# A change to a kernel

A Trainium2 kernel in Tile. Each change is traced through the code before it is run; then its result is given, and at the end why.

## The inputs

From the reference program:

~~~python
D_MODEL = 1024
BATCH = 1
SEQ = 512
DEPTH = 2
GRID_W = 64
N_MEM = 256
HEAD_DIM = 64
NA_HEADS = 6
NA_KH = 8
NA_KW = 16
DIL_PAIRS = ((128, 1), (512, 4), (2048, 16))
DIL_HEADS_PER_GROUP = 2
DIL_HEADS = 6
MEM_HEADS = 4
D_A = 384
D_B = 384
D_B_OUT = 128
D_M = 256
N_BRANCH = 3
D_IN = 3 * D_A + 3 * D_B + D_M + N_BRANCH * D_MODEL
D_FF = 2816
CONV_W = 3
Q_BLOCK = 128
RMS_EPS = 1e-6
NEG_INF = -1e30
kernel_name = 'hybrid_na_dilated_mem_encoder'
_drawn_inputs = setup_inputs
def setup_inputs(seed: int = 0) -> dict:
    key = jax.random.key(seed)
    ks = jax.random.split(key, 20)
    f32 = jnp.float32
    def nrm(k, shape, scale):
        return jax.random.normal(k, shape, f32) * scale
    def gain(k, shape):
        return 1.0 + 0.05 * jax.random.normal(k, shape, f32)
    return {
        'x': nrm(ks[0], (BATCH, SEQ, D_MODEL), 1.0),
        'mem': nrm(ks[1], (BATCH, N_MEM, D_MODEL), 1.0),
        'mem_norm_g': gain(ks[2], (D_MODEL,)),
        'g_pre_mix': gain(ks[3], (DEPTH, D_MODEL)),
        'w_in': nrm(ks[4], (DEPTH, D_MODEL, D_IN), D_MODEL ** -0.5),
        'rpb_na': nrm(ks[5], (DEPTH, NA_HEADS, 2 * NA_KH - 1, 2 * NA_KW - 1), 0.5),
        'w_mem_kv': nrm(ks[6], (DEPTH, D_MODEL, 2 * D_M), D_MODEL ** -0.5),
        'b_gate': nrm(ks[7], (DEPTH, N_BRANCH, D_MODEL), 0.1),
        'w_br_a': nrm(ks[8], (DEPTH, D_A, D_MODEL), D_A ** -0.5),
        'w_br_b': nrm(ks[9], (DEPTH, D_B_OUT, D_MODEL), D_B_OUT ** -0.5),
        'w_br_m': nrm(ks[10], (DEPTH, D_M, D_MODEL), D_M ** -0.5),
        'w_out': nrm(ks[11], (DEPTH, D_MODEL, D_MODEL), D_MODEL ** -0.5),
        'g_post_mix': gain(ks[12], (DEPTH, D_MODEL)),
        'g_pre_ffn': gain(ks[13], (DEPTH, D_MODEL)),
        'w_up': nrm(ks[14], (DEPTH, D_MODEL, 2 * D_FF), D_MODEL ** -0.5),
        'conv_w': nrm(ks[15], (DEPTH, CONV_W, 2 * D_FF), CONV_W ** -0.5),
        'conv_b': nrm(ks[16], (DEPTH, 2 * D_FF), 0.02),
        'w_down': nrm(ks[17], (DEPTH, D_FF, D_MODEL), D_FF ** -0.5),
        'g_post_ffn': gain(ks[18], (DEPTH, D_MODEL)),
    }
def setup_inputs(seed=0):
    import zlib
    import numpy as np
    out = dict(_drawn_inputs(seed))
    spreads = {}
    factors = {}
    for name, (base, spread) in spreads.items():
        noise = np.random.default_rng([zlib.crc32(name.encode()), seed]).standard_normal(out[name].shape)
        drawn = base * np.exp(spread * noise) if base else spread * noise
        out[name] = __import__('jax').numpy.asarray(drawn.astype(out[name].dtype))
    for name, factor in factors.items():
        out[name] = (out[name] * factor).astype(out[name].dtype)
    return out
~~~

## The kernel

This version passes the check below. Parts that the changes do not touch are left out, as marked.

~~~python
import heapq
import concourse.bass as bass
import concourse.tile as tile
from concourse import mybir
from concourse._compat import with_exitstack
F32 = mybir.dt.float32
F32R = mybir.dt.float32r
AF = mybir.ActivationFunctionType
ALU = mybir.AluOpType
AX = mybir.AxisListType
D_MODEL = 1024
SEQ = 512
GRID_W = 64
N_MEM = 256
NA_HEADS = 6
MEM_HEADS = 4
D_FF = 2816
KD = D_MODEL // 128
NIN = 44
NFF = D_FF // 128
RMS_EPS = 1e-6
# ... lines 22 to 39 stand in the diff
        self.clk, self.seq = 0.0, 0
        self.jobs, self.waiting, self.flags = [], [], set()
        self.prev, self.busy = None, False
    def pe(self, inst, cost):
        ins = inst.ins
        if self.prev is not None:
            self.tc.add_manual_dep(ins, self.prev.name, ORDER, reason="issue order")
        self.prev = ins
        self.clk += cost
    def spawn(self, gen, delay=0.0):
        self.seq += 1
        heapq.heappush(self.jobs, (self.clk + delay, self.seq, gen))
    def _step(self):
        due, _, gen = heapq.heappop(self.jobs)
        self.clk = max(self.clk, due)
# ... lines 55 to 59 left out
        if isinstance(got, str):
            if got in self.flags:
                self.spawn(gen)
            else:
                self.waiting.append((got, gen))
# ... lines 65 to 69 left out
    def give(self, flag):
        self.flags.add(flag)
        for f, gen in [w for w in self.waiting if w[0] == flag]:
            self.spawn(gen)
        self.waiting = [w for w in self.waiting if w[0] != flag]
    def need(self, *flags):
        for f in flags:
            while f not in self.flags:
                self._step()
class Counted:
    def __init__(self, engine, wv, fixed, rate):
        self.engine, self.wv, self.fixed, self.rate, self.t = engine, wv, fixed, rate, 0.0
    def __getattr__(self, name):
        op = getattr(self.engine, name)
        def issue(*args, **kw):
            out = kw["out"] if "out" in kw else args[0]
            n = 1
            for d in out.shape[1:]:
                n *= d
            self.t = max(self.t, self.wv.clk) + self.fixed + n * self.rate
            return op(*args, **kw)
        return issue
@with_exitstack
def tile_hybrid_encoder(ctx, tc, xT, memT, memg, vecs, rpb, w_in, w_kv, w_bra, w_brb, w_brm,
                        w_out, w_up, w_down, c_ident, c_mask, c_tab0, c_tab1, out):
    nc = tc.nc
# ... lines 96 to 103 stand in the diff
    ps_s = ctx.enter_context(tc.tile_pool(name="ps_s", bufs=2, space=bass.MemoryType.PSUM))
    ps_t = ctx.enter_context(tc.tile_pool(name="ps_t", bufs=2, space=bass.MemoryType.PSUM))
    ps_o = ctx.enter_context(tc.tile_pool(name="ps_o", bufs=1, space=bass.MemoryType.PSUM))
    uid, last_copy, last_act, crit, last_lo = [0], [None], [None], [None], {}
    wv = Woven(tc)
    def nm(s):
        uid[0] += 1
# ... lines 111 to 118 stand in the diff
        return tp.tile(list(shape), F32, tag="y", name=nm("y"), bufs=8)
    def small(tag, bufs, shape=(128, 256)):
        return tp.tile(list(shape), F32, tag=tag, name=nm(tag), bufs=bufs)
    def smalls(n=2):
        return sp.tile([128, n], F32, tag="st", name=nm("st"))
    def mmbank(shape=(128, 512)):
        return ps_mm.tile(list(shape), F32, tag="mm", name=nm("mm"))
    def sbank(shape=(128, 512)):
        return ps_s.tile(list(shape), F32, tag="s", name=nm("s"))
    def tbank(shape=(128, 512)):
        return ps_t.tile(list(shape), F32, tag="pt", name=nm("pt"))
    def obank(p=64):
        return ps_o.tile([p, 512], F32, tag="o", name=nm("o"))
    def f32(ap):
        return ap.bitcast(F32)
# ... lines 134 to 161 stand in the diff
    tab0 = const.tile([128, 2, 515], F32, name="tab0")
    tab1 = const.tile([128, 2, 256], F32, name="tab1")
    def behind(ins, other):
        if other is not None and ins is not other:
            tc.add_manual_dep(ins, other.name, ORDER, reason="issue order")
# ... lines 167 to 175 stand in the diff
            split(raw, hi, lo, eng)
            behind(last_copy[0], after)
            return [(hi[:, k, :], lo[:, k, :]) for k in range(K)]
        n = 512 // C
        w = []
        for k in range(0, K, n):
            c = min(n, K - k)
            hi, lo = slot(F32R, (128, c, C)), slot(F32R, (128, c, C))
            split(raw[:, k:k + c, :], hi, lo, eng)
            w += [(hi[:, i, :], lo[:, i, :]) for i in range(c)]
        return w
    def mm(ps, a, b, first, last, cost):
# ... lines 188 to 194 stand in the diff
    def transposes(ps, srcs):
        for i, s in enumerate(srcs):
            wv.pe(nc.tensor.transpose(ps[:, 128 * i:128 * i + 128], s, ident), 0.11)
    def linear(ps, w, rhs, cols=FULL, c0=0, k0=0, total=None):
        n = len(w)
        total = total or n
        for k in range(n):
            mm3(ps, [t[:, c0:c0 + 128] for t in w[k]], [t[:, cols] for t in rhs[k0 + k]],
                k0 + k == 0, k0 + k == total - 1, cols.stop - cols.start)
            wv.tick()
    def mm_stacked(ps, q, kh, kl, n):
        cost = n / 2400.0
        mm(ps, q, kh, True, False, cost)
        mm(ps, q, kl, False, True, cost)
    def part(hi, lo, src, scale):
        if scale is None:
            split(src, hi, lo)
# ... lines 212 to 214 left out
    def stack_split(ps, tiles, scale=None, pv=lambda t: t, tv=lambda t: t):
        for t, row in zip(tiles, (0, 64)):
            part(tv(t[row:row + 64]), tv(t[64 - row:128 - row]), pv(ps[row:row + 64]), scale)
    def twice_split(ps, his, los, scale=None, eng=None):
        for hi, lo, row in zip(his, los, (0, 64)):
            own, other = slice(row, row + 64), slice(64 - row, 128 - row)
            part(hi[own], lo[own], ps[own], scale)
            eng.tensor_copy(hi[other], hi[own])
            eng.tensor_copy(lo[other], lo[own])
# ... lines 224 to 226 left out
        ps = tbank()
# ... lines 228 to 231 left out
    def transpose_split(srcs, slot=big):
        ps = tbank()
# ... lines 234 to 237 left out
    def sumsq_add(acc, src, first, slot=None, eng=None):
        if first:
            ACT.activation(acc, src, AF.Square)
        else:
            n = acc.shape[-1]
            sq = slot((128, 256)) if slot else small("sq2", 4) if n == 256 else small("sq", 1, (128, 512))
            ACT.activation(sq, src, AF.Square)
            (eng or V).tensor_add(acc, acc, sq)
    def acctile():
        return small("acc", 2, (128, 512))
    def rstd_job(accs, n, box):
        nb = n // 128
        bank = tbank((128, n + nb))
        pr, pt = bank[:, 0:n], bank[:, n:n + nb]
        for i, a in enumerate(accs):
            for b in range(nb):
                mm(pt[:, b:b + 1], a[:, 128 * b:128 * b + 128], mean, i == 0 and b == 0,
                   i == len(accs) - 1 and b == nb - 1, 0.11)
# ... lines 256 to 308 stand in the diff
        for k in range(KD):
            t = slot(F32R, (128, 2, N_MEM))
            normed(raws[k], mg[:, k:k + 1], box[0], t[:, 0, :], t[:, 1, :])
            hm.append((t[:, 0, :], t[:, 1, :]))
        yield 1.2
        wv.give(f"mem{l}")
    def mem_v_job(l, vT, vm):
        yield 1.2
        pt = sbank((128, 2, 128))
        transposes(pt.rearrange("p a b -> p (a b)"), [vT[:, 128 * j:128 * j + 128] for j in range(2)])
        t = big(F32R, (128, 2, 2, 2, 64))
# ... lines 320 to 329 stand in the diff
                t, u = big(F32R, (128, 2, N_MEM)), big(F32R, (128, 2, N_MEM))
                twice_split(ps, (t[:, 0, :], t[:, 1, :]), (u[:, 0, :], u[:, 1, :]), None, MDUP)
                km.append((t, u))
            else:
                vT = big(F32, (128, 256))
                ACT.copy(vT, ps)
                wv.spawn(mem_v_job(l, vT, vm))
# ... lines 337 to 343 stand in the diff
        n = len(hs)
        ws, pss = grp
        for i in range(0, len(ws), 2):
            for k in range(n):
                rhs = [t[:, half] for t in hs[k]]
                for w, ps in zip(ws[i:i + 2], pss[i:i + 2]):
                    mm3(ps[:, cols or half], w[k], rhs, k == 0, k == n - 1, 256)
                wv.tick()
    def proj(l, m, hs, after=None):
        w = weights(w_in[l, m], KD, 128, after=after)
        ps = mmbank()
        linear(ps, w, hs)
        return ps
    def v_split(srcs):
        ps = tbank((128, 2, 2, 2, 64))
# ... lines 359 to 365 left out
    def mm_values(po, v, p, cols, first, last, n, view=lambda t: t):
        cost = n / 2400.0
        for i in ((1, 0) if last else (0, 1)):
            if i == 0:
                mm(cols(po), v.rearrange("p a b -> p (a b)"), view(p[0]), first, last, cost)
            else:
                mm(cols(po[0:64]), v[:, 0, :], view(p[1]), False, False, cost)
    def out_split(po, hi, lo, view=lambda t: t):
        split(view(po[0:64]), hi, lo)
        V.tensor_add(lo, view(po[64:128]), f32(lo))
    def v_job(vT, vs, flag, transpose=v_split):
        yield ready(LAT_V)
        vs.append(transpose([vT[:, 128 * j:128 * j + 128] for j in range(4)]))
        yield 1.5
        wv.give(flag)
    def softmax_rows(P, S, negmax):
        den = smalls(1)
        ACT.activation(P, S, AF.Exp, bias=negmax, scale=-1.0, accum_out=den)
        V.reciprocal(den, den)
# ... lines 385 to 409 stand in the diff
        return bass.AP(ap.tensor, ap.offset, [list(ap.ap[0]), [16, 2], [64, 8], [1, 16]])
    def a_bias(l, h):
        n01, n2r = ytile((128, 2, 256)), ytile((128, 2, 256))
        raw = n2r[:, 1, :]
        behind(nc.gpsimd.dma_start(out=raw, in_=rpb[l, h]).ins, last_lo.get(G))
        neg = (n01[:, 0, :], n01[:, 1, :], n01[:, 1, :], n2r[:, 0, :])
        for c, n in ((0, neg[0]), (1, neg[1]), (2, neg[3])):
            nc.gpsimd.tensor_sub(n, mask[:, c, :], raw)
        return neg
    def a_head_job(l, h, qkv, neg, oa):
        qs, ks, vs = qkv
        pr, row = h // 2, 64 * (h % 2)
        q, k, kl = qs[pr][h % 2], ks[pr][h % 2], ks[pr][2 + h % 2]
        P = []
        for bp in range(2):
            s = sbank((128, 2, 256))
# ... lines 426 to 438 left out
        c0, c1 = slice(0, 128), slice(128, 256)
        t0 = transpose_split([P[0][:, c0], P[3][:, c1], P[0][:, c1], P[1][:, c0]])
        yield ready(LAT_T2)
        t1 = transpose_split([P[1][:, c1], P[2][:, c0], P[2][:, c1], P[3][:, c0]])
        yield ready(LAT_T)
        po = obank(128)
        four = lambda t: t.rearrange("p (b q) -> p b q", b=4)
        order = ((0, t0, 0, lambda t: four(t)[:, 0:4:3, :]), (2, t1, 0, lambda t: t[:, 128:384]),
                 (1, t0, 256, lambda t: t[:, 0:256]), (3, t1, 256, lambda t: t[:, 256:512]))
        for i, (j, t, off, cols) in enumerate(order):
            mm_values(po, vs[pr][j][h % 2], [u[:, off:off + 256] for u in t], cols, i == 0, i == 3, 256,
                      (lambda u: u.rearrange("p (b q) -> p b q", b=2)) if j == 0 else (lambda u: u))
        if h % 2 == 0:
            oa.append((big(), big()))
        dh, dl = oa[pr]
        out_split(po, a_block(dh[row:row + 64, :]), a_block(dl[row:row + 64, :]),
                  lambda t: four(t).rearrange("p b (i c) -> p b i c", i=8))
        yield 1.5
        wv.give(f"oa{l}.{h}")
    def b_cls(ap):
# ... lines 459 to 490 stand in the diff
        row = 64 * sl
        P, S1 = [], ytile((128, 2, 256))
        for c2 in range(2):
            r = 2 * cp + c2
            rsl = slice(128 * r, 128 * r + 128)
            S = ytile()
            s0 = sbank()
            mm_stacked(s0, qs[0][sl][:, rsl], ks[0][sl], ks[0][2 + sl], 512)
            m0, m1 = smalls(1), smalls(1)
            V.tensor_tensor_reduce(out=S, in0=s0, in1=tab0[:, sl, 3 - r:515 - r],
                                           op0=ALU.add, op1=ALU.min, accum_out=m0, scale=1.0, scalar=3e38)
            s1 = sbank((128, 2, 128))
            for g in (1, 2):
                mm1(s1[:, g - 1, :], qs[g][sl][:, rsl], ks[g][:, rsl], True, True, 128)
            V.tensor_tensor_reduce(out=S1[:, c2, :], in0=s1.rearrange("p a b -> p (a b)"), in1=tab1[:, sl, :],
                                           op0=ALU.add, op1=ALU.min, accum_out=m1, scale=1.0, scalar=3e38)
            V.tensor_tensor(out=m0, in0=m0, in1=m1, op=ALU.min)
# ... lines 508 to 518 left out
        for i in range(3):
            tt.append((transpose_copy if i == 2 else transpose_split)(
                [P[c2][2 * i + a] for a in range(2) for c2 in range(2)]))
            yield ready(LAT_T2) if i < 2 else ready(LAT_T)
        for kt in range(4):
# ... lines 524 to 528 left out
            for g in (1, 2):
                for c2 in range(2):
                    r = 2 * cp + c2
                    vsl = slice(128 * r + row, 128 * r + row + 64)
                    off = 256 * (g - 1) + 128 * c2
                    mm1(po[0:64, 128 * r:128 * r + 128], vs[g][:, vsl], tt[2][:, off:off + 128], False, False, 128)
        if cp == 1:
            dh, dl = ob
# ... lines 537 to 545 stand in the diff
        q, (kh, kl) = qm[pr][h % 2], km[pr]
        P = []
        for qp in range(2):
            s = sbank((128, 2, 256))
            for q2 in range(2):
                qsl = slice(128 * (2 * qp + q2), 128 * (2 * qp + q2) + 128)
                mm_stacked(s[:, q2, :], q[:, qsl], kh[:, h % 2, :], kl[:, h % 2, :], 256)
            m = smalls(2)
            V.tensor_reduce(out=m, in_=s, op=ALU.min, axis=AX.X)
            S = ytile((128, 2, 256))
            for q2 in range(2):
                softmax_rows(S[:, q2, :], s[:, q2, :], m[:, q2:q2 + 1])
                P.append(S[:, q2, :])
            yield LAT_QK if qp == 0 else ready(LAT_SM)
# ... lines 560 to 572 left out
    def attention_job(l, qkva, qkvb, qm, km, vm, oa, ob, om):
        neg = a_bias(l, 0)
        for h in range(NA_HEADS):
            yield f"va{l}.{h // 2}"
            nxt = a_bias(l, h + 1) if h + 1 < NA_HEADS else None
            wv.spawn(a_head_job(l, h, qkva, neg, oa))
            neg = nxt
            yield STEP_A
        for g in range(3):
            yield f"vb{l}.{g}"
        yield f"oa{l}.5"
        ob.append((ktile(), ktile()))
        for sl in range(2):
            po = obank(128)
            for cp in range(2):
                wv.spawn(b_job(l, sl, cp, qkvb, po, ob[0]))
                yield STEP_B
            yield f"ob{l}.{sl}"
        yield f"qm{l}"
# ... lines 592 to 602 stand in the diff
            V.tensor_mul(acc[m], psb, gs)
# ... lines 604 to 653 stand in the diff
            ACT.activation(sqs[k], x[k][:, half], AF.Square)
            if k % 2:
                V.tensor_add(sqs[k], sqs[k], sqs[k - 1])
# ... lines 657 to 780 stand in the diff
    ident = np.eye(128, dtype=f32)
    mask = np.empty((3, 128, 256), f32)
    for n, b in enumerate((0, 1, 3)):
        c = 16 * b + np.arange(16)
        kc = 16 * b - 8 + np.arange(32)
        start = np.clip(c - 8, 0, GRID_W - 16)[:, None]
        ok = (kc[None, :] >= start) & (kc[None, :] < start + 16)
        ok = np.broadcast_to(ok.reshape(1, 16, 2, 1, 16), (8, 16, 2, 8, 16)).reshape(128, 256)
# ... lines 789 to 803 left out
def _layout(inputs):
# ... lines 805 to 807 left out
    def tiles(w, c):
        d, n = w.shape[1:]
        return np.ascontiguousarray(w.reshape(L, d // 128, 128, n // c, c).transpose(0, 3, 2, 1, 4))
    def cols(v):
# ... lines 812 to 816 left out
    vec = np.concatenate([cols(g["g_pre_mix"]), cols(g["g_post_mix"]), cols(g["g_pre_ffn"]), cols(g["g_post_ffn"]),
# ... lines 818 to 823 left out
    a["w_in"] = tiles(g["w_in"], 128)
    a["w_kv"] = tiles(g["w_mem_kv"], 128)
    a["w_bra"] = tiles(g["w_br_a"], 128)
    a["w_brb"] = tiles(g["w_br_b"], 512)
    a["w_brm"] = tiles(g["w_br_m"], 256)
    a["w_out"] = tiles(g["w_out"], 128)
    a["w_up"] = tiles(g["w_up"], 128)
# ... lines 831 to 835 left out
def kernel(**inputs):
# ... lines 837 to 844 left out
    for name in _INS:
        a = laid[name]
        arrays[f"in_{name}_dram"] = a
        args.append(nc.dram_tensor(f"in_{name}_dram", a.shape, _mybir.dt.from_np(a.dtype), kind="ExternalInput").ap())
    args.append(nc.dram_tensor("out_0_dram", (128, KD, SEQ), F32, kind="ExternalOutput").ap())
# ... lines 850 to 854 left out
~~~

## The check

Each version is built for the chip and then run in the instruction-level simulator with its race detector on. The run must end, and the outputs must be finite and agree with the reference within bounds. A version can fail by a data race, a semaphore race, a deadlock, NaN or inf, wrong values, a read of memory that it has not written, or a refusal by the build. The simulator fills memory that was never written with NaN and refuses most reads of bytes that still belong to an earlier tile. Tile gives a tile its slot at its first write; tiles of one tag take their slots in the order in which the code first writes them, while other ready work may be reordered; a deadlock over slots is found when the kernel is built. The race detector takes semaphore waits and drains, with what follows from them, as order. Queue order serves between TensorE's matmuls and transposes, except in the row-tile case below; on another engine it does not order a compute instruction's write after an earlier compute instruction's read, whatever the distance. It also counts as data races, when nothing orders them, two engines on one PSUM bank and 32-partition quadrant, reads included; two matmuls from different row tiles of one tiling mode into one bank and quadrant; and two Pool instructions in which different Q7 cores both read or both write the same 16 partitions, the cores being counted from each operand's start partition. A wait on an engine's compute instruction covers its earlier compute instructions. Most reads of SBUF or PSUM bytes last written under another tensor's name are refused, padding included.

## Change 1, to the kernel above

~~~diff
--- before.py
+++ after.py
@@ -22,18 +22,14 @@
 BIG = 1e30
 HALVES = (slice(0, 256), slice(256, 512))
 FULL = slice(0, 512)
-FIRST = (0, 3, 6, 1, 4, 7)
+LEAD_IN, LEAD_UP = (0, 3, 6, 1), (0, 22, 1, 23)
 ORDER = mybir.DependencyInfo(mybir.DependencyClass.NoSync, mybir.DependencyReason.DATA)
 V_PRE, V_POST, V_PREF, V_POSTF, V_BG, V_CW, V_CB = 0, 8, 16, 24, 32, 56, 188
 V_N = 232
 LAT_QK, LAT_SM, LAT_T, LAT_V, LAT_T2 = 1.0, 4.5, 1.5, 2.0, 0.6
 STEP_A, STEP_B, STEP_M = 9.0, 9.0, 5.5
-SQG, LOG, GEN, KVE = {0: (), 1: ()}, {0: (), 1: ()}, 'GGVGVG', 'VVGG'
-SD1 = 4.0
 MARGIN = 0.3
-SB = True
 TAILG = (0, 2, 4, 6)
-KVD, GWD, NG, LAT1 = 7.3, 1.0, 2, 12.0
 class Woven:
     def __init__(self, tc):
         self.tc, self.nc = tc, tc.nc
@@ -96,8 +92,7 @@
     depth = w_in.shape[0]
     const = ctx.enter_context(tc.tile_pool(name="const", bufs=1))
     wp = ctx.enter_context(tc.tile_pool(name="wp", bufs=3))
-    mp = ctx.enter_context(tc.tile_pool(name="mp", bufs=32))
-    hp = ctx.enter_context(tc.tile_pool(name="hp", bufs=16))
+    mp = ctx.enter_context(tc.tile_pool(name="mp", bufs=48))
     tp = ctx.enter_context(tc.tile_pool(name="tp", bufs=2))
     sp = ctx.enter_context(tc.tile_pool(name="sp", bufs=12))
     ps_mm = ctx.enter_context(tc.tile_pool(name="ps_mm", bufs=3, space=bass.MemoryType.PSUM))
@@ -111,8 +106,6 @@
         return f"{s}_{uid[0]}"
     def big(dt=F32R, shape=(128, 512)):
         return mp.tile(list(shape), dt, tag="m", name=nm("m"))
-    def htile(dt=F32R, shape=(128, 512)):
-        return hp.tile(list(shape), dt, tag="h", name=nm("h"))
     def ktile(dt=F32R, shape=(128, 512)):
         return tp.tile(list(shape), dt, tag="ka", name=nm("ka"), bufs=12)
     def ytile(shape=(128, 512)):
@@ -134,28 +127,24 @@
     G = nc.gpsimd
     ACT, V = Counted(nc.scalar, wv, 0.1, 0.8e-3), Counted(nc.vector, wv, 0.065, 1.05e-3)
     DUP, MDUP = G, G
-    MSQ = G
     def ready(least):
         return max(least, max(ACT.t, V.t) - wv.clk + MARGIN)
     xs = [const.tile([128, 4, 512], F32, name=f"x{i}") for i in range(2)]
     x = [xs[k // 4][:, k % 4, :] for k in range(KD)]
-    def load_x(half):
-        for k in range(0, KD, 2):
+    vec = const.tile([128, depth, V_N], F32, name="vec")
+    nc.scalar.dma_start(out=vec, in_=vecs)
+    def load_x(half, ks=range(0, KD, 2)):
+        for k in ks:
             nc.sync.dma_start(out=xs[k // 4][:, k % 4:k % 4 + 2, half], in_=xT[:, k:k + 2, half])
-    load_x(HALVES[0])
     eps = const.tile([128, 1], F32, name="eps")
     nc.gpsimd.memset(eps, RMS_EPS)
     ACT.activation(smalls(1), eps, AF.Sqrt)
     mean = const.tile([128, 1], F32, name="mean")
     nc.gpsimd.memset(mean, 1.0 / D_MODEL)
-    ones = const.tile([128, 128], F32, name="ones")
-    nc.gpsimd.memset(ones, 1.0)
     zero = const.tile([128, 8], F32, name="zero")
     nc.gpsimd.memset(zero, 0.0)
     ident = const.tile([128, 128], F32, name="ident")
     nc.gpsimd.dma_start(out=ident, in_=c_ident)
-    vec = const.tile([128, depth, V_N], F32, name="vec")
-    nc.gpsimd.dma_start(out=vec, in_=vecs)
     mg = const.tile([128, KD], F32, name="mg")
     nc.gpsimd.dma_start(out=mg, in_=memg)
     mask = const.tile([128, 3, 256], F32, name="mask")
@@ -167,9 +156,15 @@
     def split(src, hi, lo, eng=None):
         last_copy[0] = ACT.copy(hi, src).ins
         last_lo[eng or V] = (eng or V).tensor_sub(lo, src, f32(hi)).ins
-    def weights(src, K, C, slot=None, eng=None, after=None):
-        raw = wp.tile([128, K, C], F32, tag="wraw", name=nm("wraw"))
-        nc.sync.dma_start(out=raw, in_=src)
+    def load_w(src, K, C, ks=None, raw=None):
+        if raw is None:
+            raw = wp.tile([128, K, C], F32, tag="wraw", name=nm("wraw"))
+        ks = ks or slice(0, K)
+        nc.sync.dma_start(out=raw[:, ks, :], in_=src[:, ks, :])
+        return raw
+    def weights(src, K, C, slot=None, eng=None, after=None, raw=None):
+        if raw is None:
+            raw = load_w(src, K, C)
         if slot is None:
             hi = wp.tile([128, K, C], F32R, tag="whi", name=nm("whi"), bufs=2)
             lo = wp.tile([128, K, C], F32R, tag="wlo", name=nm("wlo"), bufs=2)
@@ -188,7 +183,7 @@
         wv.pe(nc.tensor.matmul(ps, a, b, start=first, stop=last), cost)
     def mm3(ps, a, b, first, last, n=512):
         (ah, al), (bh, bl) = a, b
-        cost = max(n, 256) / 2400.0
+        cost = (max(n, 256) + 32) / 2400.0
         mm(ps, ah, bh, first, False, cost)
         mm(ps, ah, bl, False, False, cost)
         mm(ps, al, bh, False, last, cost)
@@ -256,53 +251,73 @@
         rs = smalls(nb)
         crit[0] = ACT.activation(rs, pt, AF.Sqrt, bias=eps, scale=1.0).ins
         V.reciprocal(rs, rs)
-        diag = small("h32", 4, (128, n))
+        yield 0.8
         for b in range(nb):
-            V.tensor_scalar_mul(diag[:, 128 * b:128 * b + 128], ident, rs[:, b:b + 1])
-        yield 1.2
-        mm(pr, ones, diag, True, True, n * 4 / 2400.0)
+            one = rs[:, b:b + 1]
+            wide = bass.AP(one.tensor, one.offset, [list(one.ap[0]), [0, 128]])
+            mm(pr[:, 128 * b:128 * b + 128], wide, ident, True, True, 0.22)
         box.append(pr)
     def normed(src, g, rs, hi, lo, eng=None):
-        h32 = small("h32", 4)
+        h32 = small("h32", 3)
         V.scalar_tensor_tensor(out=h32, in0=src, scalar=g, in1=rs, op0=ALU.mult, op1=ALU.mult)
         split(h32, hi, lo, eng)
-    def pre_norm_job(l, goff, acc, hs, i):
+    def raw_split(l, goff, k, cols, h):
+        g = vec[:, l, goff + k:goff + k + 1]
+        ACT.activation(h[0][:, cols], x[k][:, cols], AF.Copy, scale=g)
+        V.scalar_tensor_tensor(out=h[1][:, cols], in0=x[k][:, cols], scalar=g, in1=f32(h[0][:, cols]),
+                               op0=ALU.mult, op1=ALU.subtract)
+    def factor_job(l, goff, accs, i, R):
         half, box = HALVES[i], []
-        yield from rstd_job(acc if isinstance(acc, list) else [acc[:, half]], 256, box)
-        for k in range(KD):
-            normed(x[k][:, half], vec[:, l, goff + k:goff + k + 1], box[0], hs[k][0][:, half], hs[k][1][:, half],
-                   G if k in LOG[l > 0 and goff == V_PRE] else V)
-        crit[0] = last_copy[0]
-        yield 1.2
-        wv.give(f"h{l}.{goff}.{i}")
+        yield from rstd_job(accs, 256, box)
+        ACT.copy(R[:, half], box[0])
+        if i == 1:
+            yield 0.6
+            wv.give(f"R{l}.{goff}")
+    def rtile():
+        return tp.tile([128, 512], F32, tag="R", name=nm("R"), bufs=1)
+    def scaled(ps, R, scale=None):
+        y = ytile()
+        if scale is None:
+            V.tensor_mul(y, ps, R)
+        else:
+            V.scalar_tensor_tensor(out=y, in0=ps, scalar=scale, in1=R, op0=ALU.mult, op1=ALU.mult)
+        return y
     def post_norm_tile(l, goff, m, ps, og, acc, cols, first, acc_cols=None):
         sumsq_add(acc[:, acc_cols or cols], ps, first)
         ACT.activation(og[m][:, cols], ps, AF.Copy, scale=vec[:, l, goff + m:goff + m + 1])
-    def end_job(l, goff, og, acc, acc2, i, then, lat, more=()):
+    def end_job(l, goff, og, acc, i, nxt, lat, more=()):
         half, box = HALVES[i], []
         yield lat
         yield from rstd_job([acc[:, half]] + list(more), 256, box)
         for k in range(KD):
             V.tensor_mul(og[k][:, half], og[k][:, half], box[0])
-            (G if then is None and i and k in TAILG else V).tensor_add(x[k][:, half], x[k][:, half], og[k][:, half])
-            if acc2 is not None:
-                sumsq_add(acc2[:, half], x[k][:, half], k == 0, None, G if k in SQG[goff == V_POSTF] else V)
+            (G if nxt is None and i and k in TAILG else V).tensor_add(x[k][:, half], x[k][:, half], og[k][:, half])
+            if nxt is None:
+                nc.sync.dma_start(out=out[:, k, half], in_=x[k][:, half])
             else:
-                nc.sync.dma_start(out=out[:, k, half], in_=x[k][:, half])
-        if then is not None:
-            yield 9.0
-            yield from then(i)
+                raw_split(nxt[0], nxt[1], k, half, nxt[2][k])
+            if k == 0:
+                first = max(ACT.t, V.t)
+        if nxt is None:
+            return
+        yield max(0.5, first - wv.clk + MARGIN)
+        wv.give(f"h{nxt[0]}.{nxt[1]}.{i}")
+        acc2 = nxt[4]
+        for k in range(KD):
+            sumsq_add(acc2[:, half], x[k][:, half], k == 0)
+        yield ready(1.0)
+        yield from factor_job(nxt[0], nxt[1], [acc2[:, half]], i, nxt[3])
     def h_tiles():
-        return [(htile(), htile()) for _ in range(KD)]
+        return [(big(), big()) for _ in range(KD)]
     def mem_norm_job(l, hm, slot):
         raws = []
         for k2 in range(KD // 2):
             t = slot(F32, (128, 2, N_MEM))
             nc.scalar.dma_start(out=t, in_=memT[:, 2 * k2:2 * k2 + 2, :])
             raws += [t[:, 0, :], t[:, 1, :]]
-        acc = small("h32", 4)
+        acc = small("h32", 3)
         for k in range(KD):
-            sumsq_add(acc, raws[k], k == 0, None, MSQ if l else V)
+            sumsq_add(acc, raws[k], k == 0)
         yield 14.0
         box = []
         yield from rstd_job([acc], N_MEM, box)
@@ -320,10 +335,10 @@
         split(pt.rearrange("p a (b d) -> p a b d", b=2), t[:, :, :, 0, :], t[:, :, :, 1, :])
         vm.append(t)
         wv.give(f"vm{l}.{len(vm)}")
-    def mem_kv(l, hm, km, vm, pre=()):
+    def mem_kv(l, hm, km, vm):
         wv.need(f"mem{l}")
         for m in range(4):
-            w = pre[m] if pre else weights(w_kv[l, m], KD, 128)
+            w = weights(w_kv[l, m], KD, 128)
             ps = mmbank((128, N_MEM))
             linear(ps, w, hm, slice(0, N_MEM))
             if m < 2:
@@ -337,7 +352,7 @@
     def group_weights(srcs, engs):
         return [weights(s, KD, 128, big, e) for s, e in zip(srcs, engs)]
     def group_banks():
-        return [mmbank(), mmbank(), sbank(), sbank(), obank(128), tbank()]
+        return [sbank(), sbank(), obank(128), mmbank()]
     def run_group(grp, hs, half, flag, cols=None):
         if flag:
             wv.need(flag)
@@ -385,25 +400,26 @@
         V.tensor_scalar_mul(P, P, den)
     def a_block(ap):
         return ap.rearrange("p (i b c) -> p b i c", i=8, b=4)
-    def a_q(ps, qkv):
+    def a_q(ps, R, qkv):
         tiles = (big(), big())
-        stack_split(ps, tiles, None, a_block, lambda t: t.rearrange("p (b i c) -> p b i c", b=4, i=8))
+        stack_split(scaled(ps, R), tiles, None, a_block, lambda t: t.rearrange("p (b i c) -> p b i c", b=4, i=8))
         qkv[0].append(tiles)
-    def a_k(ps, qkv):
+    def a_k(ps, R, qkv):
         kk = [ktile(F32R, (128, 528)) for _ in range(4)]
         for t in kk:
             nc.gpsimd.tensor_copy(t[:, 0:8], zero)
             nc.gpsimd.tensor_copy(t[:, 520:528], zero)
         inner = [t[:, 8:520] for t in kk]
-        twice_split(ps, inner[:2], inner[2:], -0.125, DUP)
+        twice_split(scaled(ps, R, -0.125), inner[:2], inner[2:], None, DUP)
         qkv[1].append(kk)
-    def a_v(ps, qkv, flag):
+    def a_v(ps, R, qkv, flag):
         vT = small("sq", 1, (128, 512))
-        ps3 = ps.rearrange("p (r c) -> p r c", r=8)
+        ps3, R3 = (t.rearrange("p (r c) -> p r c", r=8) for t in (ps, R))
         vv = vT.rearrange("p (j r c) -> p j r c", j=4, r=8)
-        ACT.copy(vv[:, 1:4], ps3[:, :, 8:56].rearrange("p r (j c) -> p j r c", j=3))
-        V.tensor_copy(vv[:, 0, :, 8:16], ps3[:, :, 0:8])
-        V.tensor_copy(vv[:, 0, :, 0:8], ps3[:, :, 56:64])
+        mid = [t[:, :, 8:56].rearrange("p r (j c) -> p j r c", j=3) for t in (ps3, R3)]
+        V.tensor_mul(vv[:, 1:4], *mid)
+        V.tensor_mul(vv[:, 0, :, 8:16], ps3[:, :, 0:8], R3[:, :, 0:8])
+        V.tensor_mul(vv[:, 0, :, 0:8], ps3[:, :, 56:64], R3[:, :, 56:64])
         wv.spawn(v_job(vT, qkv[2], flag))
     def kwin(t, b):
         ap = t[:, 16 * b:16 * b + 480]
@@ -459,32 +475,33 @@
         return ap.rearrange("p (j r) -> p r j", r=4)
     def r3(t):
         return t.rearrange("p (r j) -> p r j", r=4)
-    def b_q(g, ps, qkv):
+    def b_q(g, ps, R, qkv):
+        y = scaled(ps, R, -0.125)
         if g > 0:
             tiles = (big(F32), big(F32))
             for t, row in zip(tiles, (0, 64)):
                 G.memset(t[64 - row:128 - row, :], 0.0)
-                ACT.activation(r3(t[row:row + 64]), b_cls(ps[row:row + 64]), AF.Copy, scale=-0.125)
+                ACT.copy(r3(t[row:row + 64]), b_cls(y[row:row + 64]))
             qkv[0].append(tiles)
             return
         tiles = (big(), big())
-        stack_split(ps, tiles, -0.125, b_cls, r3)
+        stack_split(y, tiles, None, b_cls, r3)
         qkv[0].append(tiles)
-    def b_k(g, ps, qkv):
+    def b_k(g, ps, R, qkv):
         if g > 0:
             t = big(F32)
-            ACT.copy(r3(t), b_cls(ps))
+            V.tensor_mul(r3(t), b_cls(ps), b_cls(R))
             qkv[1].append(t)
             return
         kk = [big() for _ in range(4)]
-        twice_split(ps, kk[:2], kk[2:], None, DUP)
+        twice_split(scaled(ps, R), kk[:2], kk[2:], None, DUP)
         qkv[1].append(kk)
-    def b_v(g, ps, qkv, flag):
+    def b_v(g, ps, R, qkv, flag):
         vT = small("sq", 1, (128, 512))
         if g == 0:
-            ACT.copy(vT, ps)
+            V.tensor_mul(vT, ps, R)
         else:
-            ACT.copy(r3(vT), b_cls(ps))
+            V.tensor_mul(r3(vT), b_cls(ps), b_cls(R))
         wv.spawn(v_job(vT, qkv[2], flag, transpose_copy if g else v_split))
     def b_job(l, sl, cp, qkv, po, ob):
         qs, ks, vs = qkv
@@ -537,9 +554,9 @@
             out_split(po, b_cls(dh[row:row + 64, :]), b_cls(dl[row:row + 64, :]), r3)
             yield 1.5
             wv.give(f"ob{l}.{sl}")
-    def m_q(ps, qm):
+    def m_q(ps, R, qm):
         tiles = (ktile(), ktile())
-        stack_split(ps, tiles, -0.125)
+        stack_split(scaled(ps, R, -0.125), tiles)
         qm.append(tiles)
     def m_head_job(l, h, qm, km, vm, om):
         pr, row = h // 2, 64 * (h % 2)
@@ -592,11 +609,11 @@
         for h in range(MEM_HEADS):
             wv.spawn(m_head_job(l, h, qm, km, vm, om))
             yield STEP_M
-    def gated(l, br, m, hs, wbr, c0, ob, acc):
+    def gated(l, br, m, hs, R, wbr, c0, ob, acc):
         psg = proj(l, 20 + 8 * br + m, hs)
-        gs = ytile()
+        gs = scaled(psg, R)
         c = V_BG + 8 * br + m
-        last_act[0] = ACT.activation(gs, psg, AF.Sigmoid, bias=vec[:, l, c:c + 1], scale=1.0).ins
+        last_act[0] = ACT.activation(gs, gs, AF.Sigmoid, bias=vec[:, l, c:c + 1], scale=1.0).ins
         psb = mmbank()
         linear(psb, wbr, ob, FULL, c0)
         if br == 0:
@@ -604,50 +621,54 @@
         else:
             V.tensor_mul(gs, psb, gs)
             (V if br == 2 and m >= 6 else G).tensor_add(acc[m], acc[m], gs)
-    def conv(l, m, ps):
-        y = ytile()
+    def conv(l, m, ps, R):
+        u, y = scaled(ps, R), ytile()
         col = lambda o: vec[:, l, o + m:o + m + 1]
-        ACT.activation(y, ps, AF.Identity, bias=col(V_CB), scale=col(V_CW + 44))
-        V.scalar_tensor_tensor(out=y[:, 1:512], in0=ps[:, 0:511], scalar=col(V_CW), in1=y[:, 1:512],
+        ACT.activation(y, u, AF.Identity, bias=col(V_CB), scale=col(V_CW + 44))
+        V.scalar_tensor_tensor(out=y[:, 1:512], in0=u[:, 0:511], scalar=col(V_CW), in1=y[:, 1:512],
                                        op0=ALU.mult, op1=ALU.add)
-        V.scalar_tensor_tensor(out=y[:, 0:511], in0=ps[:, 1:512], scalar=col(V_CW + 88), in1=y[:, 0:511],
+        V.scalar_tensor_tensor(out=y[:, 0:511], in0=u[:, 1:512], scalar=col(V_CW + 88), in1=y[:, 0:511],
                                        op0=ALU.mult, op1=ALU.add)
         return y
-    def sublayer_end(l, goff, w_of, rhs, n_half, then, lat=(1.4, 1.8), mid=None):
+    def sublayer_end(l, goff, w_of, rhs, n_half, nxt, fill=()):
         with tc.issue_after(last_act[0]):
             ACT.activation(smalls(1), eps, AF.Sqrt)
         og = [ytile() for _ in range(KD)]
         acc = acctile()
-        acc2 = acctile() if then is not None else None
         n0 = KD - n_half
         total = len(rhs)
-        def one(m, ps, parts, cols, first):
-            k0 = 0
-            for w in parts:
+        fill = list(fill)
+        for m in range(n0):
+            ps, k0 = mmbank(), 0
+            for w in w_of(m, None):
                 w = w()
-                linear(ps, w, rhs, cols, 0, k0, total)
+                linear(ps, w, rhs, FULL, 0, k0, total)
                 k0 += len(w)
-            post_norm_tile(l, goff, m, ps, og, acc, cols, first)
-        for m in range(n0):
-            one(m, mmbank(), w_of(m, None), FULL, m == 0)
+            post_norm_tile(l, goff, m, ps, og, acc, FULL, m == 0)
+            if m > 0 and fill:
+                fill.pop(0)()
         ws = {m: [p() for p in w_of(m, m - n0)] for m in range(n0, KD)}
-        if mid is not None:
-            mid()
         more = []
         for i, half in enumerate(HALVES):
             order = list(range(n0, KD) if i == 0 else range(KD - 1, n0 - 1, -1))
             while order:
-                n = 2 if n0 == 0 and i == 0 and len(order) == KD else 1
-                pair, order = order[:n], order[n:]
-                pss = [(sbank if SB and n0 == 0 and m % 2 else mmbank)((128, 256)) for m in pair]
-                run_group(([sum(ws[m], []) for m in pair], pss), rhs, half, None, slice(0, 256))
-                for m, ps in zip(pair, pss):
-                    if then is None and i and not order:
-                        more.append(small("sq2", 4))
-                        post_norm_tile(l, goff, m, ps, og, more[0], half, True, slice(0, 256))
-                    else:
-                        post_norm_tile(l, goff, m, ps, og, acc, half, n0 == 0 and len(order) + len(pair) == KD and m == pair[0])
-            wv.spawn(end_job(l, goff, og, acc, acc2, i, None if then is None else (lambda i: then(acc2, i)), lat[i], more))
+                m = order.pop(0)
+                ps = mmbank((128, 256))
+                run_group(([sum(ws[m], [])], [ps]), rhs, half, None, slice(0, 256))
+                if nxt is None and i and not order:
+                    more.append(small("sq2", 4))
+                    post_norm_tile(l, goff, m, ps, og, more[0], half, True, slice(0, 256))
+                else:
+                    post_norm_tile(l, goff, m, ps, og, acc, half, False)
+            wv.spawn(end_job(l, goff, og, acc, i, nxt, (1.4, 1.8)[i], more))
+    held = []
+    def evacuate(flag, fn):
+        held.append((flag, fn))
+        release()
+    def release(most=99):
+        while held and (held[0][0] in wv.flags or len(held) > most):
+            wv.need(held[0][0])
+            held.pop(0)[1]()
     def first_squares(half):
         sqs = [ytile((128, 256)) for _ in range(KD)]
         for k in range(KD):
@@ -657,124 +678,124 @@
             if k in (3, 5):
                 V.tensor_add(sqs[k], sqs[k], sqs[k - 2])
         return sqs[5::2]
-    hs = h_tiles()
-    wv.spawn(pre_norm_job(0, V_PRE, first_squares(HALVES[0]), hs, 0))
-    gw = group_weights([w_in[0, m] for m in FIRST[:2]], (V, G))
+    hs, R = h_tiles(), rtile()
+    raws = []
+    for m in LEAD_IN[:2]:
+        raws.append(load_w(w_in[0, m], KD, 128, slice(0, 4)))
+    load_x(HALVES[0], (2,))
+    for m, raw in zip(LEAD_IN, raws):
+        load_w(w_in[0, m], KD, 128, slice(4, 8), raw)
+    load_x(HALVES[0], (4, 6))
+    gw = []
+    for k in range(KD):
+        raw_split(0, V_PRE, k, HALVES[0], hs[k])
+        if k == 0:
+            gw += [weights(None, KD, 128, big, V, raw=raw) for raw in raws]
+    wv.give(f"h0.{V_PRE}.0")
+    raws = [load_w(w_in[0, m], KD, 128) for m in LEAD_IN[2:3]]
     load_x(HALVES[1])
-    wv.need(f"h0.{V_PRE}.0")
-    with tc.issue_after(last_copy[0]):
-        sqs = first_squares(HALVES[1])
-    wv.spawn(pre_norm_job(0, V_PRE, sqs, hs, 1), SD1)
-    gw += group_weights([w_in[0, m] for m in FIRST[2:]], (V, G, V, G))
+    raws += [load_w(w_in[0, m], KD, 128) for m in LEAD_IN[3:]]
+    gw += [weights(None, KD, 128, big, V, raw=raws[0])]
+    for k in range(KD):
+        raw_split(0, V_PRE, k, HALVES[1], hs[k])
+    wv.give(f"h0.{V_PRE}.1")
+    gw += [weights(None, KD, 128, big, V, raw=raws[1])]
+    for i in range(2):
+        wv.spawn(factor_job(0, V_PRE, first_squares(HALVES[i]), i, R), (13.0, 20.0)[i])
     for t, c in ((mask, c_mask), (tab0, c_tab0), (tab1, c_tab1)):
         nc.sync.dma_start(out=t, in_=c)
-    hm = []
-    wv.spawn(mem_norm_job(0, hm, big), 6.0)
-    km, vm = [], []
     for l in range(depth):
+        hm, km, vm = [], [], []
+        wv.spawn(mem_norm_job(l, hm, big), 22.0)
         pss = group_banks()
         for i in range(2):
             run_group((gw, pss), hs, HALVES[i], f"h{l}.{V_PRE}.{i}")
         fence = crit[0]
-        if l == 0:
-            mem_kv(l, hm, km, vm)
         qkva, qkvb, qm, oa, ob, om = ([], [], []), ([], [], []), [], [], [], []
         wv.spawn(attention_job(l, qkva, qkvb, qm, km, vm, oa, ob, om))
+        flag, n = f"R{l}.{V_PRE}", 0
         for pr in range(3):
             for i, evac in enumerate((a_q, a_k, a_v)):
-                ps = pss[3 * pr + i] if pr < 2 else proj(l, 3 * i + pr, hs, fence if i < 2 else None)
-                evac(ps, qkva, *([f"va{l}.{pr}"] if i == 2 else []))
+                if n == 6:
+                    mem_kv(l, hm, km, vm)
+                ps = pss[n] if n < len(pss) else proj(l, 3 * i + pr, hs, fence if n < 6 else None)
+                n += 1
+                evacuate(flag, lambda evac=evac, ps=ps, more=[f"va{l}.{pr}"] if i == 2 else []: evac(ps, R, qkva, *more))
+                if n > len(pss):
+                    release(5)
+        wv.need(flag)
+        release()
         for g in range(3):
             if g > 0:
                 wv.need(f"oa{l}.{2 * g - 1}")
-            b_q(g, proj(l, 9 + g, hs), qkvb)
-            b_k(g, proj(l, 12 + g, hs), qkvb)
-            b_v(g, proj(l, 15 + g, hs), qkvb, f"vb{l}.{g}")
+            b_q(g, proj(l, 9 + g, hs), R, qkvb)
+            b_k(g, proj(l, 12 + g, hs), R, qkvb)
+            b_v(g, proj(l, 15 + g, hs), R, qkvb, f"vb{l}.{g}")
         wv.need(f"oa{l}.5")
         for i in range(2):
-            m_q(proj(l, 18 + i, hs), qm)
+            m_q(proj(l, 18 + i, hs), R, qm)
         wv.give(f"qm{l}")
         acc = [None] * KD
         for m in range(KD):
             if m == 4:
                 wv.need(f"ob{l}.1")
             acc[m] = big(F32)
-            gated(l, 0, m, hs, weights(w_bra[l, m], 3, 128, big), 0, oa, acc)
+            gated(l, 0, m, hs, R, weights(w_bra[l, m], 3, 128, big), 0, oa, acc)
         for m in range(KD):
             if m % 4 == 0:
                 wb = weights(w_brb[l, m // 4], 1, 512, big)
-            gated(l, 1, m, hs, wb, 128 * (m % 4), ob, acc)
+            gated(l, 1, m, hs, R, wb, 128 * (m % 4), ob, acc)
         wv.need(*[f"om{l}.{h}" for h in range(MEM_HEADS)])
         ms = []
         for m in range(KD):
             if m % 2 == 0:
                 wb = weights(w_brm[l, m // 2], 2, 256, big)
-            gated(l, 2, m, hs, wb, 128 * (m % 2), om, acc)
+            gated(l, 2, m, hs, R, wb, 128 * (m % 2), om, acc)
             hi, lo = big(), big()
             split(acc[m], hi, lo)
             ms.append((hi, lo))
-        up = (0, 22, 1, 23, 2, 24)
-        WOUT = (ktile, ktile, None, None, big)
-        hs = h_tiles()
-        sublayer_end(l, V_POST, lambda m, i: [lambda: weights(w_out[l, m], KD, 128, WOUT[min(i, 4)])],
-                     ms, 8, lambda a, i, l=l, hs=hs: pre_norm_job(l, V_PREF, a, hs, i))
-        gw = group_weights([w_up[l, m] for m in up], (G,) * 6)
-        pss = group_banks()
+        hs, R, gw = h_tiles(), rtile(), []
+        sublayer_end(l, V_POST, lambda m, i: [lambda: weights(w_out[l, m], KD, 128, None if i is None else ktile)],
+                     ms, 2, (l, V_PREF, hs, R, acctile()),
+                     [lambda m=m: gw.extend(group_weights([w_up[l, m]], (V,))) for m in LEAD_UP])
+        pss = dict(zip(LEAD_UP, group_banks()))
         for i in range(2):
-            run_group((gw, pss), hs, HALVES[i], f"h{l}.{V_PREF}.{i}")
-        fs, fence, n = [], crit[0], 0
-        for j in range(NFF):
-            ys = []
-            for half in range(2):
-                m = j + NFF * half
-                if m in up:
-                    ps = pss[up.index(m)]
-                else:
-                    n += 1
-                    w = weights(w_up[l, m], KD, 128, after=fence if n <= 2 else None)
-                    ps = mmbank()
-                    linear(ps, w, hs)
-                ys.append(conv(l, m, ps))
+            run_group((gw, list(pss.values())), hs, HALVES[i], f"h{l}.{V_PREF}.{i}")
+        fs, fence, n, flag = [], crit[0], 0, f"R{l}.{V_PREF}"
+        def mixed(j, p0, p1):
+            ys = [conv(l, j + NFF * i, p, R) for i, p in enumerate((p0, p1))]
             last_act[0] = ACT.activation(ys[0], ys[0], AF.Gelu_apprx_tanh).ins
             V.tensor_mul(ys[0], ys[0], ys[1])
             hi, lo = (big if j < 16 else ktile)(), (big if j < 16 else ktile)()
             split(ys[0], hi, lo)
             fs.append((hi, lo))
+        for j in range(NFF):
+            pair = []
+            for m in (j, j + NFF):
+                if m in pss:
+                    pair.append(pss[m])
+                else:
+                    n += 1
+                    w = weights(w_up[l, m], KD, 128, after=fence if n <= 2 else None)
+                    pair.append(mmbank())
+                    linear(pair[-1], w, hs)
+            evacuate(flag, lambda j=j, pair=pair: mixed(j, *pair))
+            if j >= 2:
+                release(0)
         def w_of(m, i):
             return [lambda p0=p0, pn=pn: weights(w_down[l, m, :, p0:p0 + pn, :], pn, 128,
-                                                 htile if i is not None and (i == 1 or p0 == 16) else None)
+                                                 big if i is not None and (i == 1 or p0 == 16) else None)
                     for p0, pn in ((0, 8), (8, 8), (16, 6))]
         if l == depth - 1:
             sublayer_end(l, V_POSTF, w_of, fs, 2, None)
             while wv.jobs:
                 wv._step()
         else:
-            hm, km, vm = [], [], []
-            wv.spawn(mem_norm_job(l + 1, hm, htile))
-            box, pre = [], []
-            def then(a, i, l=l, box=box):
-                if i == 0:
-                    box.extend(h_tiles())
-                return pre_norm_job(l + 1, V_PRE, a, box, i)
-            gw = []
-            def kv_ahead(l=l, pre=pre, gw=gw):
-                pre.append(weights(w_kv[l + 1, 0], KD, 128, htile))
-                yield KVD
-                for i in (1, 2, 3):
-                    yield 0.9
-                    pre.append(weights(w_kv[l + 1, i], KD, 128, big, G if KVE[i] == 'G' else V))
-                wv.give(f"kv{l + 1}")
-                for m in range(NG):
-                    yield GWD
-                    gw.extend(group_weights([w_in[l + 1, FIRST[m]]], [G if GEN[m] == 'G' else V]))
-                wv.give(f"gw{l + 1}")
-            sublayer_end(l, V_POSTF, w_of, fs, 1, then, (1.4, LAT1), lambda: wv.spawn(kv_ahead()))
-            wv.need(f"kv{l + 1}")
-            mem_kv(l + 1, hm, km, vm, pre)
-            wv.need(f"gw{l + 1}")
-            gw += group_weights([w_in[l + 1, m] for m in FIRST[NG:]], [G if e == 'G' else V for e in GEN[NG:]])
-            wv.need(f"h{l + 1}.{V_PRE}.0")
-            hs = box
+            gw, R = [], rtile()
+            lead = [lambda m=m: gw.extend(group_weights([w_in[l + 1, m]], (V,))) for m in LEAD_IN]
+            hs = h_tiles()
+            sublayer_end(l, V_POSTF, w_of, fs, 1, (l + 1, V_PRE, hs, R, acctile()), lead[:3])
+            lead[3]()
 def _consts():
     import numpy as np
     f32 = np.float32
~~~

### Trace

1. The hunks in order.
   - Constants: `FIRST`, `KVD`, `NG` and others go. `LEAD_IN, LEAD_UP` name four lead weight blocks each.
   - Pools: `hp` (16 slots) goes and `mp` grows from 32 to 48. `htile` goes.
   - Setup: `vec` is loaded on the scalar queue, `ones` goes, and `load_x` gains `ks`. The call `load_x(HALVES[0])` is deleted here.
   - `weights` gains `load_w` and `raw`; the cost in `mm3` changes.
   - `rstd_job` broadcasts through a stride-0 stationary operand. `h32` goes from 4 to 3 buffers.
   - `raw_split`, `factor_job`, `rtile` (tag "R", one buffer) and `scaled` are new. `end_job` writes the next sublayer's hi/lo tiles.
   - `mem_kv` loses `pre`; `group_banks` returns four banks.
   - `a_q`, `a_k`, `a_v`, `b_*`, `m_q`, `gated` and `conv` multiply by `R`.
   - `sublayer_end` takes `nxt` and `fill`; `evacuate` and `release` are new.
   - The main body gets a new lead-in, `mem_kv` at `n == 6`, and `mixed`.

2. Space. Slots of 2048 bytes: 32 + 16 = 48, so `mp` is even. `ones` gives back 512 bytes and `h32` 1024; "R" takes 2048. The net growth is 512 bytes. Printed total: const 16384 + 1856 + 512 + 32 + 3072 + 4128 + 2048 + 96 = 28128; `wp` 12288 + 16384 = 28672; `mp` 98304; `ka` 25344; `y` 16384; `sq2` 4096; `sq` 2048; `acc` 4096; `h32` 3072; `R` 2048; `st` about 384. The sum is 212576, against about 212992 usable as the Trainium skill's SBUF page gives it. It fits by a few hundred bytes if the left-out lines open no further tag.

3. The broadcast. `wide` is 128 copies of `rs[:, b]`, so `wide.T @ ident` gives row m, column n = rs[n]. Each call has `start=True` in a bank whose `pt` columns hold a finished sum already read by the Sqrt. The Trainium skill's PSUM page says a first matmul clears bits over the bank, not data, so column block 0 survives block 1's start. The values are right.

4. PSUM banks while waiting for R. `group_banks` holds two "s", one "o" and one "mm"; `proj` at n = 4 and n = 5 takes the other two "mm". After the sixth, `release(5)` sees 6 > 5 and calls `wv.need`. `factor_job` needs only "pt". Does any held bank block it? No: "pt" has two buffers and none is held. For the FFN, j = 2 takes the last two "mm" banks and then `release(0)` empties the list. This closes.

5. The "m" slots. At w_out: `ms` 16 + `gw` 16 + new `hs` 16 = 48. At up: `hs` 16 + `fs` 32 = 48, after `gw` is consumed. At down in layer 0: `fs` 32 + three leads 12 + the `p0 == 16` part 4 = 48. `hs` for layer 1 then waits for `fs`, which is freed by PE matmuls that do not read `hs`. No cycle appears there. In attention `hm` keeps 8 slots until `mem_kv`; with `hs` 16, two pairs' q and v about 8, `km`, `vm` and `vT` 8, and one head's transposes and output 6, the count is about 46.

6. "sq" has one buffer, and if all six evacuations were still held, `release` would emit `a_v` for pairs 0 and 1 before `v_job` of pair 0 emits its transposes. The second `vT` write waits for the first's release. No PE work needed by those transposes depends on the second `vT`, so it only delays.

7. "R" has one buffer. The old R's last readers are `gated` or `mixed`, all emitted before the next `factor_job`. The flag is given by i = 1 only; i = 0 is spawned earlier (13.0 against 20.0 in the lead-in), so both halves are written by then.

8. Algebra. `hs` holds x·g and R multiplies after the projection. `conv` scales before its taps and bias, and `gated` before its sigmoid bias. The -0.125 is passed in `a_k`, `b_q` and `m_q` as before. This closes.

9. Who writes x? `xs` is only allocated: `xs = [const.tile([128, 4, 512], F32, ...)]`. Its only loader is `load_x`, `nc.sync.dma_start(out=xs[k // 4][:, k % 4:k % 4 + 2, half], ...)`, which fills blocks k and k+1 for each k in `ks`. The calls left are:
   - `load_x(HALVES[0], (2,))`: blocks 2, 3, columns 0 to 255.
   - `load_x(HALVES[0], (4, 6))`: blocks 4 to 7, columns 0 to 255.
   - `load_x(HALVES[1])`: ks = 0, 2, 4, 6, so all eight blocks, columns 256 to 511.

   Blocks 0 and 1, columns 0 to 255, have no call.

10. Could another line supply them? The setup hunk prints `- load_x(HALVES[0])` with only `eps` following the new definition. That hunk covers old lines 134 to 161, and the lines after it, the `tab0` and `tab1` tiles, are printed. The last hunk begins at `hs, R = h_tiles(), rtile()`; before the first `load_x` stands a loop holding only `load_w(w_in[0, m], KD, 128, slice(0, 4))`. The left-out ranges lie inside helper functions or the host code. The only other writer of x is `end_job`'s `V.tensor_add(x[k]...)`, which is later and itself reads x.

11. The first reader. In the lead-in, k = 0 calls `raw_split(0, V_PRE, 0, HALVES[0], hs[0])`, whose first instruction is `ACT.activation(h[0][:, cols], x[k][:, cols], AF.Copy, scale=g)` with `cols` = 0 to 255. It reads `xs[0][:, 0, 0:256]`, never written under any name. Tile sees no producer, so it makes no wait. k = 1 does the same, and `first_squares(HALVES[0])` reads both again. These bytes are NaN in the simulator.

12. Remaining places. `load_w` splits K into slices 0–4 and 4–8, which cover all 8 blocks of the two lead weights. The fourth raw load waits for one of three "wraw" slots, freed by splits already emitted. `vec` arrives on the scalar queue, and its reads are tracked.

13. Weighing. The unseen tags (step 2) and the job timing (steps 5 and 7) are at most possible troubles. The missing load of blocks 0 and 1 is certain on every schedule and is met at the first activation of the lead-in. The forecast is a read of memory never written.

Verdict before the run: it reads memory that it has not written, or goes out of bounds (chance of passing: 3 in 100).

### Result

The version read memory that it had not written, or went out of bounds.

~~~text
RuntimeError: Attempt to read data for sbuf tensor x0_82 (id: 6) accessed memory that's uninitialized
~~~

## Trying a fix

Steps 9 to 11 of the trace found this fault: tensor `x0_82` is `xs[0]`, and its blocks 0 and 1, columns 0 to 255, have no load. A repair must supply that load before the first `raw_split`; the head of the lead-in puts it first on the sync queue.

~~~diff
--- before.py
+++ after.py
@@ -680,4 +680,5 @@
         return sqs[5::2]
     hs, R = h_tiles(), rtile()
+    load_x(HALVES[0], (0,))
     raws = []
     for m in LEAD_IN[:2]:
~~~

With k = 0 loaded, the calls (0,), (2,), (4, 6) and the full second half cover all eight blocks in both column halves, each once. Tile makes the first activation wait for the new DMA. The patch adds no tile and no slot. What remains is the change's own risk: a few hundred bytes of SBUF to spare, the 48 "m" slots, and any fault that the early stop hid. Chance of passing: 88 in 100.

The patched version passed the check.

The run confirms the cause and the forecast: the one added load cures the fault, gives up no printed part of the change, and its readers now wait for it. The printed code shows no second place that lacks such a load. The forecast's few hundred bytes rest on no further tag opening in left-out lines. The patched version was not run on a chip, and the other hunks were tested only together.

## Why change 1 failed

The check refuses most reads of memory that was never written, and for a read of `x` here Tile makes a wait only from what wrote those bytes, so a missing load leaves that read with no load to wait for. Before the change, the deleted `load_x(HALVES[0])` protected these lines: its loop over k = 0, 2, 4 and 6 filled every block of the first half.

A chip would be harmed too (not run): by the code, nothing brings that quarter of the first half's channels in from `xT`, so the outputs would be computed in part from whatever SBUF held.

The trace in hindsight. The forecast was right. Steps 9 to 11 decided it by listing the `load_x` calls, and the run bears them out. The space total of step 2 recounts, as do the banks of step 4 and the 48-slot counts of step 5 at w_out, up and down. Step 5's "about 46" in attention leans on left-out helper lines, and step 2 on no further tag opening in them. The patched version passed with both unchanged, which settles the doubts of steps 2, 4, 5, 6 and 7 for the build and simulator only.

To carry over. When a change splits one whole load into several partial calls around new work, list the index ranges of all remaining calls and check that, before each read, the calls ahead of it cover every block that it touches.
